# A change to a kernel

A Trainium2 kernel in Tile. Each change is traced through the code before it is run; then its result is given, and at the end why.

## The inputs

From the reference program:

~~~python
D_MODEL = 1024
BATCH = 1
SEQ = 256
DEPTH = 1
D_RNN = 1024
RNN_BLOCKS = 16
RNN_BW = D_RNN // RNN_BLOCKS
CONV_W = 4
LRU_C = 8.0
N_HEADS = 16
N_KV = 4
HEAD_DIM = 64
GROUP = N_HEADS // N_KV
WINDOW = 128
BLOCK_Q = 128
Q_DIM = N_HEADS * HEAD_DIM
KV_DIM = N_KV * HEAD_DIM
N_EXPERTS = 32
TOP_K = 4
D_FF = 1024
SWIGLU_LIMIT = 7.0
SWIGLU_ALPHA = 1.702
MOE_BLOCK = 128
EPS = 1e-6
SPLITS = (D_RNN, D_RNN, Q_DIM, KV_DIM, KV_DIM, D_MODEL, D_MODEL)
D_IN = sum(SPLITS)
DEPTH_2 = 2
GRID_W = 64
CTX_LEN = 256
CONV_CH = 512
CONV_WIDTH = 31
N_HEADS_2 = 8
V_DIM = 2 * HEAD_DIM
QK_W = N_HEADS_2 * 2 * HEAD_DIM
ATTN_W = N_HEADS_2 * V_DIM
Q_BLOCK = 128
ROPE_BASE = 10000.0
POOL_CH = 512
POOL_WINDOWS = (2, 4, 8, 16)
POOL_GROUP = POOL_CH // len(POOL_WINDOWS)
N_BRANCH = 3
D_FF_2 = -(-(8 * D_MODEL) // (3 * 256)) * 256
N_MOD = 6
COL_A = 0
COL_Q = COL_A + 2 * CONV_CH
COL_K = COL_Q + QK_W
COL_V = COL_K + QK_W
COL_P = COL_V + ATTN_W
COL_G = COL_P + POOL_CH
def setup_inputs(seed=0):
    out = dict(first_inputs(seed))
    for name, value in second_inputs(seed + 1).items():
        if name != "x":
            out[name + "_2"] = value
    return out
def setup_inputs(seed=0):
    import zlib
    import numpy as np
    out = dict(_drawn_inputs(seed))
    spreads = {}
    factors = {'norm_post_ffn': 3.899,
     'rg_b_a': 8.0,
     'rg_b_x': 8.0,
     'attn_sinks': 4.13,
     'router_b': 3.161,
     'moe_b1': 7.95,
     'moe_b2': 8.0,
     'g_pre_mix_2': 6.784,
     'g_post_mix_2': 7.201,
     'b_gate_2': 8.0,
     'conv_b_2': 8.0,
     'conv_ln_g_2': 8.0,
     'conv_ln_b_2': 8.0,
     'lam_q1_2': 8.0,
     'lam_k1_2': 8.0,
     'lam_q2_2': 4.056,
     'lam_k2_2': 4.667,
     'subln_g_2': 8.0,
     'g_pre_ffn_2': 5.383,
     'g_post_ffn_2': 7.511}
    for name, (base, spread) in spreads.items():
        noise = np.random.default_rng([zlib.crc32(name.encode()), seed]).standard_normal(out[name].shape)
        drawn = base * np.exp(spread * noise) if base else spread * noise
        out[name] = __import__('jax').numpy.asarray(drawn.astype(out[name].dtype))
    for name, factor in factors.items():
        out[name] = (out[name] * factor).astype(out[name].dtype)
    return out
~~~

## The kernel

This version passes the check below. Parts that the changes do not touch are left out, as marked.

~~~python
import math
from contextlib import ExitStack
import numpy as np
import concourse.bass as bass
import concourse.tile as tile
from concourse import mybir
F32 = mybir.dt.float32
F32R = mybir.dt.float32r
BF16 = mybir.dt.bfloat16
I32 = mybir.dt.int32
U32 = mybir.dt.uint32
AF = mybir.ActivationFunctionType
OP = mybir.AluOpType
AX = mybir.AxisListType
PSUM = bass.MemoryType.PSUM
EPS = 1e-6
NE = 32
# ... lines 18 to 27 left out
NEG = 1e30
HEADS = 16
CONVW = 31
WINS = (2, 4, 8, 16)
RAW = 6
RATIO_C = 0.36
START_B = 4
# ... lines 35 to 41 stand in the diff
def _fm(w):
    k, n = w.shape
    kt = k // 128
    c = 2048 // kt
# ... lines 46 to 52 left out
def _consts():
    ident = np.eye(128, dtype=np.float32)
# ... lines 55 to 57 left out
    dist = (t[:, None] + 128 - np.arange(256)[None, :]).astype(np.float32)
    dist = np.where((dist >= 0) & (dist < 128), dist, np.float32(NEG)).astype(np.float32)
    dist = np.concatenate([dist, dist[:, 128:]], axis=1)
# ... lines 61 to 82 left out
    key = np.broadcast_to(np.float32(NE - 1) - np.arange(NE, dtype=np.float32), (128, NE))
# ... lines 84 to 91 left out
    return np.ascontiguousarray(np.concatenate(list(parts.values()), axis=1).astype(np.float32)), off
# ... lines 93 to 134 left out
    rows, rw = {}, []
# ... lines 136 to 148 left out
        return np.repeat(b.reshape(3, 4, 1, 512), 32, axis=2).reshape(3, 128, 512)
# ... lines 150 to 185 left out
    for _ in gen:
# ... lines 187 to 198 left out
def drive(main, side, ratio):
    acc = 0.0
    for w in main:
        acc += ratio * w
        while acc >= 1.0:
            acc -= 1.0
            if next(side, None) is None:
                acc = 0.0
                break
class _Path:
    def __init__(self, k, dense, score, side):
        self.k, self.dense, self.score, self.side = k, dense, score, side
        self.nd = self.ns = 0
        self.later, self.rate = [], 8
        self.ahead, self.slots, self.wins = [], [], []
# ... lines 214 to 216 left out
    def pss(self):
        self.ns += 1
        return self.k.bank(self.score[self.ns % len(self.score)])
    def put(self, i, f):
        while len(self.slots) <= i:
            self.slots.append([])
        self.slots[i].append(f)
    def tick(self, n=1):
        for _ in range(min(n, len(self.slots))):
            for f in self.slots.pop(0):
                f()
    def spread(self, n=None):
        for _ in range(len(self.later) if n is None else min(n, len(self.later))):
# ... lines 230 to 232 left out
        for _ in range(min(WIN, len(self.wins))):
# ... lines 234 to 237 left out
    def pool(self, name, bufs=1):
        return self.k.tc.tile_pool(name=name, bufs=bufs, side=self.side, reuse_waits="tile")
class _Kernel:
    def __init__(self, tc, ctx, A, cols, rows, dbg=None):
        self.tc, self.nc, self.A = tc, tc.nc, A
        self.V, self.S, self.G, self.T = tc.nc.vector, tc.nc.scalar, tc.nc.gpsimd, tc.nc.tensor
        self.coff, self.roff = cols, rows
        self.dbg = dbg
        self.px = _Path(self, ["a"], ["b"], "left")
        self.pc = _Path(self, ["c"], ["c"], "right")
# ... lines 248 to 250 left out
        self.dp = ctx.enter_context(tc.tile_pool(name="dram", bufs=1, space=bass.MemoryType.DRAM))
        self.pp = ctx.enter_context(tc.tile_pool(name="ps", bufs=1, space=PSUM))
# ... lines 253 to 260 left out
        self.ident = self.cst(self.cp, "ident")
# ... lines 262 to 278 left out
    def pst(self):
        return self.bank("t")
# ... lines 281 to 302 left out
    def fm(self, p, src, act, kt, use):
        raw = self.raw(p, src)
        nf = 8 // kt
        ps = None
        for half in range(2):
            wh, wl = self.split(p, raw[:, half * 1024:(half + 1) * 1024])
            for ft in range(nf):
# ... lines 310 to 313 left out
                for k in range(kt):
                    w = slice((ft * kt + k) * 128, (ft * kt + k) * 128 + 128)
                    ah, al = act(k)
# ... lines 317 to 324 left out
    def tm(self, p, src, act, kt, use):
        raw = self.raw(p, src)
        hv = []
        for k0 in range(0, kt, 4):
            n = min(4, kt - k0)
            hv.append(self.split(p, raw[:, k0 * 256:(k0 + n) * 256], n * 256))
        ps = p.psd().rearrange("p (a n) -> p a n", a=2)
        for t in range(2):
            for k in range(kt):
                wh, wl = hv[k // 4]
                w = slice((k % 4) * 256, (k % 4) * 256 + 256)
                ah, al = act(k)
                ah, al = ah[:, t * 128:(t + 1) * 128], al[:, t * 128:(t + 1) * 128]
# ... lines 338 to 344 left out
    def tm2(self, p, srcs, act, kt, use):
# ... lines 346 to 352 left out
        for t in range(2):
            ps = p.psd()
            for c in range(2):
                o = ps[:, c * 256:(c + 1) * 256]
                for k in range(kt):
                    wh, wl = hv[c * nh + k // 4]
                    w = slice((k % 4) * 256, (k % 4) * 256 + 256)
                    ah, al = act(k)
                    ah, al = ah[:, t * 128:(t + 1) * 128], al[:, t * 128:(t + 1) * 128]
                    self.T.matmul(o, ah, wh[:, w], start=(k == 0), stop=False)
                    self.T.matmul(o, al, wh[:, w], start=False, stop=False)
                    self.T.matmul(o, ah, wl[:, w], start=False, stop=(k == kt - 1))
            use(t, ps)
        p.spread(2 * p.rate)
    def silu_cols(self, pool, c, n, name):
        t = pool.tile([128, n], F32, name=name + "t")
        s = pool.tile([128, n], F32, name=name + "s")
        self.S.activation(t, c, AF.Tanh, scale=0.5)
        self.V.scalar_tensor_tensor(s, t, 1.0, c, op0=OP.add, op1=OP.mult)
        self.V.tensor_scalar(s, s, 0.5, None, op0=OP.mult)
        return s
    def mod_group(self, st, wsrc, bsrc, post, g, gd, colT, parts, tag="c"):
        ps = self.bank(tag)
        for k in range(8):
            raw = self.load(wsrc[k * 128:(k + 1) * 128, g * 2048:(g + 1) * 2048])
            for j in range(4):
                self.T.matmul(ps[32 * j:32 * j + 32, :], st[:, k, :], raw[:, 512 * j:512 * (j + 1)],
                              start=(k == 0), stop=(k == 7), tile_position=(0, 32 * j))
# ... lines 381 to 385 left out
        if g:
            h = slice(64 * g - 64, 64 * g)
            gg = self.modp.tile([128, 512], F32, name="gpost", tag="gpost")
# ... lines 389 to 394 stand in the diff
        for ct, r in zip(colT, parts):
            self.V.tensor_copy(ct[:, g * 16:(g + 1) * 16].rearrange("p (j b) -> p b j", j=4), pt[:, :, :, r])
        yield 1
    def gain_row(self, pool, gd, j0, r, tag="grow"):
        g = pool.tile([128, 2048 if tag == "raw" else 1024], F32, name="grow", tag=tag, bufs=RAW if tag == "raw" else 1)[:, 0:1024]
        for jj in range(2):
            p = 32 * (j0 + jj) + r
            self.nc.sync.dma_start(g[:, jj * 512:(jj + 1) * 512], gd[p:p + 1, :].to_broadcast([128, 512]))
# ... lines 403 to 407 left out
    def rstd_to(self, r, ss, n, width):
        q = self.V.tensor_scalar(r, ss, 1.0 / width, EPS, op0=OP.mult, op1=OP.add)
        self.G.tensor_tensor(r, r, self.pw.to_broadcast([128, n]), op=OP.pow)
        return q
    def row_ss(self, pool, x, ss):
        sq = pool.tile([128, 1024], BF16, name="nsq", tag="nf", bufs=2)
        for a in range(2):
            self.S.activation(sq, x[:, a, :], AF.Square, accum_out=ss[:, a:a + 1])
    def pin(self, ins):
        return self.tc.keep_in_program_order(ins)
    def transposed(self, pool, x, r, use, tiles=(0, 1)):
        for a in tiles:
            dg = pool.tile([128, 128], F32, name="dg", tag="dg", bufs=2)
            self.dg = self.V.tensor_scalar(dg, self.ident, r[:, a:a + 1], None, op0=OP.mult)
            for k in range(0, 8, 4):
                pt = self.pst().rearrange("p (k t) -> p k t", k=4)
                for kk in range(4):
                    self.T.matmul(pt[:, kk], x[:, a, (k + kk) * 128:(k + kk + 1) * 128], dg, start=True, stop=True)
                use(a, k, pt)
    def norm_fm(self, pool, x, r, Ac, Bc, hh, hl, turn=None):
        fs = []
        def use(a, k, ps):
            f = pool.tile([128, 4, 128], F32, name="nf", tag="nf", bufs=2 if turn is None else 4)
            for kk in range(4):
                i = k + kk
                q = self.S.activation(f[:, kk], ps[:, kk], AF.Identity, bias=Bc[:, i:i + 1], scale=Ac[:, i:i + 1])
                if turn is not None:
                    self.pin(q)
            fs.append((a, k, f))
            if turn is None:
                split()
        def split():
            a, k, f = fs.pop(0)
            t = slice(a * 128, (a + 1) * 128)
            pin = self.pin if turn is not None else lambda i: i
# ... lines 443 to 452 left out
    def res_part(self, pool, st, j, y, G, src, a, sl, x, acc=False):
# ... lines 454 to 467 left out
        for i, _ in tiles:
            self.sq = self.S.activation(jk, y[:, i, sl], AF.Square, accum_out=st[:, i, 1, j:j + 1])
            self.V.scalar_tensor_tensor(jv, y[:, i, sl], 2.0, x[:, i, sl], op0=OP.mult, op1=OP.mult,
                                        accum_out=st[:, i, 2, j:j + 1])
    def res_end(self, pool, st, nj, y, x, a, ss, nr):
        V = self.V
# ... lines 474 to 483 left out
        for h in range(2):
            sl = slice(h * 512, (h + 1) * 512)
# ... lines 486 to 489 left out
    def block1(self, x, hook):
        nc, tc, A, V, S, G, T = self.nc, self.tc, self.A, self.V, self.S, self.G, self.T
        p = self.px
        modT = self.modT
        with ExitStack() as es:
# ... lines 495 to 536 left out
            yah = sp.tile([128, 8, 256], F32R, name="yah")
            yal = sp.tile([128, 8, 256], F32R, name="yal")
            with ExitStack() as es1:
                rp = es1.enter_context(p.pool("b1r"))
                tp = es1.enter_context(p.pool("b1rt", 2))
                rg = rp.tile([128, 2, 8, 128], F32, name="rg")
                nc.sync.dma_start(rg, A["rg"].rearrange("g p (k j) -> p g k j", k=8))
                hr = rp.tile([128, 8, 256], F32, name="hr")
                self.dist = self.cst(rp, "dist")
                self.sink = self.row(rp, "sink")
                bv = self.row(rp, "b_v")
                kz = rp.tile([128, 4, 256], F32, name="kz")
                vt = rp.tile([128, 2, 256], F32, name="vt")
                def xr(ch):
                    def use(_, ps):
                        k0 = ch * 2
                        xp = tp.tile([128, 2, 259], F32, name="xp", tag="xp", bufs=1)
                        G.memset(xp[:, :, 0:3], 0.0)
                        xc = tp.tile([128, 2, 256], F32, name="xc", tag="xc", bufs=1)
                        for f in range(2):
                            k = k0 + f
                            S.activation(xp[:, f, 3:259], ps[:, f], AF.Identity, bias=self.col("b_xr", k))
                            V.tensor_scalar(xc[:, f], xp[:, f, 0:256], self.col("cw1", k), self.col("cb1", k),
                                            op0=OP.mult, op1=OP.add)
                            for j in range(1, 4):
                                V.scalar_tensor_tensor(xc[:, f], xp[:, f, j:j + 256], self.col("cw1", j * 8 + k),
                                                       xc[:, f], op0=OP.mult, op1=OP.add)
                        tr = tp.tile([128, 2, 256], F32, name="tr", tag="tr", bufs=1)
# ... lines 565 to 571 stand in the diff
                                T.matmul(pg[:, g], rg[:, g, k, :], xc[:, f], start=True, stop=True)
                            S.activation(tr[:, f], pg[:, 0], AF.Tanh, bias=hba[:, k:k + 1], scale=0.5)
# ... lines 574 to 588 stand in the diff
                        k = ch * 2
                        z = tp.tile([128, 2, 256], F32, name="gz", tag="gz", bufs=1)
                        u = tp.tile([128, 2, 256], F32, name="gu", tag="gu", bufs=1)
                        for f in range(2):
                            S.activation(z[:, f], ps[:, f], AF.Identity, bias=self.col("b_gr", k + f))
                        S.activation(u, z, AF.Square)
                        V.tensor_scalar(u, u, 0.044715, 1.0, op0=OP.mult, op1=OP.add)
                        G.tensor_mul(u, u, z)
                        S.activation(u, u, AF.Tanh, scale=0.7978845608028654)
                        V.scalar_tensor_tensor(u, u, 1.0, z, op0=OP.add, op1=OP.mult)
                        V.scalar_tensor_tensor(u, u, 0.5, hr[:, k:k + 2, :], op0=OP.mult, op1=OP.mult)
                        S.activation(yrh[:, k:k + 2, :], u, AF.Copy)
                        V.tensor_sub(yrl[:, k:k + 2, :], u, yrh[:, k:k + 2, :].bitcast(F32))
                    self.fm(p, wi[4 + ch], act, 8, use)
                def kk(ch):
                    def use(_, ps):
                        for f in range(2):
                            kv = ch * 2 + f
                            S.activation(kz[:, kv, :], ps[:, f], AF.Identity, bias=self.col("b_k", kv))
                    self.fm(p, wi[12 + ch], act, 8, use)
                def vv():
                    self.tm(p, A["w_v1"][0], act, 8,
                            lambda ps: V.tensor_add(vt, ps, bv[:, None, :].to_broadcast([128, 2, 256])))
                def qq(ch):
                    def use(_, ps):
                        for f in range(2):
# ... lines 615 to 626 stand in the diff
            ml = mp.tile([128, 8, 256], F32R, name="ml")
            mix = sp.tile([128, 2, 1024], F32, name="mix", tag="yrh")
            st = mp.tile([128, 2, 3, 3], F32, name="rst")
            wo = A["w_o1"]
            for ch in range(4):
# ... lines 632 to 634 left out
                def gate(b):
                    def use(_, ps):
                        t = tp.tile([128, 2, 256], F32, name="tg", tag="tg")
                        for f in range(2):
                            S.activation(t[:, f], ps[:, f], AF.Tanh, bias=b[:, k + f:k + f + 1], scale=0.5)
                        ta.append(t)
                    return use
                def first(_, ps):
                    V.scalar_tensor_tensor(m, ta[0], 1.0, ps, op0=OP.add, op1=OP.mult)
                def second(_, ps):
                    V.scalar_tensor_tensor(ta[1], ta[1], 1.0, ps, op0=OP.add, op1=OP.mult)
                    V.tensor_add(m, m, ta[1])
                    S.activation(mh[:, k:k + 2, :], m, AF.Copy, scale=0.5)
# ... lines 648 to 655 left out
                self.fm(p, wo[4 + ch], _kt(yah, yal), 8, second)
                yield 1
            hook()
            g1 = self.gain_row(mp, self.modg, 0, 0)
            for ch in range(2):
                self.tm(p, A["w_out1"][ch], _kt(mh, ml), 8,
                        lambda ps, ch=ch: self.res_part(mp, st, ch, mix, g1, ps, None, slice(ch * 256, ch * 256 + 256), x))
                yield 1
            def last(a, ps):
                self.res_part(mp, st, 2, mix, g1, ps, a, slice(512, 1024), x)
                self.res_end(mp, st, 3, mix, x, a, self.ssx, self.nrx)
            self.tm2(p, [A["w_out1"][2], A["w_out1"][3]], _kt(mh, ml), 8, last)
            yield 2
        self.dump("x1", x)
    def heads1(self, at, f, qf, kz, vt, yah, yal):
# ... lines 671 to 718 stand in the diff
        p = self.px
        with ExitStack() as es:
            sp = es.enter_context(p.pool("moe"))
            A2 = sp.tile([128, 8], F32, name="A2")
            B2 = modT[:, 24:32]
            V.scalar_tensor_tensor(A2, modT[:, 32:40], 1.0, self.col("npf"), op0=OP.add, op1=OP.mult)
            b1 = sp.tile([128, 512], F32, name="b1")
            nc.sync.dma_start(b1, A["b1"])
            xn = sp.tile([128, 2, 1024], F32, name="xn2")
            acc = sp.tile([128, 2, 1024], F32, name="acc")
            posm = sp.tile([128, 2, NE], F32, name="posm")
            gate = sp.tile([128, 2, NE], F32, name="gate")
            cnt = sp.tile([128, NE], F32, name="cnt")
            iota = self.cst(sp, "iota")
            Sq = sp.tile([128, 4, NE], F32, name="Sq")
            idf = sp.tile([128, NE], F32, name="idf")
            ids = sp.tile([128, NE], I32, name="ids")
            base = sp.tile([128, NE], F32, name="base")
# ... lines 737 to 751 stand in the diff
                rk = self.cst(rp, "rank")
                rb = self.row(rp, "rb")
# ... lines 754 to 767 stand in the diff
                    V.max(v8, lg[:, a])
                    V.max_index(i8, v8, lg[:, a])
                    V.tensor_copy(f8, i8)
                    oh = rp.tile([128, 4, NE], F32, name="oh", tag="oh", bufs=2)
                    V.tensor_tensor(oh, iota[:, None, 0:NE].to_broadcast([128, 4, NE]),
                                    f8[:, 0:4, None].to_broadcast([128, 4, NE]), op=OP.is_equal)
# ... lines 774 to 799 stand in the diff
                T.matmul(pr[:, 0, 0:NE], rk[:, 36:37].to_broadcast([128, 128]), S4, start=True, stop=True)
                T.matmul(pr[:, 1, 0:NE], kcol[:, 2:3].to_broadcast([128, 128]), S4, start=True, stop=True)
                V.tensor_copy(idf, pr[:, 0, 0:NE])
                V.tensor_copy(ids, pr[:, 0, 0:NE])
                V.tensor_sub(cnt, pr[:, 1, 0:NE], rk[:, 69:101])
                V.tensor_copy(base, rk[:, 69:101])
                for a, (v8, oh) in enumerate(tops):
                    nm = rp.tile([128, 1], F32, name="nm", tag="nm")
                    sm = rp.tile([128, 1], F32, name="sm", tag="sm")
                    V.tensor_scalar(nm, v8[:, 0:1], -1.0, None, op0=OP.mult)
                    S.activation(v8[:, 0:4], v8[:, 0:4], AF.Exp, bias=nm, accum_out=sm)
                    V.reciprocal(sm, sm)
                    V.tensor_scalar(v8[:, 0:4], v8[:, 0:4], sm, None, op0=OP.mult)
                    V.tensor_tensor(oh, oh, v8[:, 0:4, None].to_broadcast([128, 4, NE]), op=OP.mult)
                    V.reduce_sum(gate[:, a], oh.rearrange("p j e -> p e j"), axis=AX.X)
                pt = self.pst().rearrange("p (i t) -> p i t", i=2)
                for a in range(2):
                    T.transpose(pt[0:NE, 0, a * 128:(a + 1) * 128], gate[:, a, :], self.ident)
                    T.transpose(pt[0:NE, 1, a * 128:(a + 1) * 128], posm[:, a, :], self.ident)
                V.tensor_copy(gT, pt[0:NE, 0])
                pT = rp.tile([NE, 256], F32, name="pT")
                V.tensor_copy(pT, pt[0:NE, 1])
                pr = self.pst().rearrange("p (a n) -> p a n", a=4)
                for a in range(2):
                    for i in range(2):
                        T.matmul(pr[:, 2 * i + a, 0:NE], (gT, pT)[i][:, a * 128:(a + 1) * 128], S4[0:NE], start=True, stop=True)
                V.tensor_copy(gate, pr[:, 0:2, 0:NE])
                V.tensor_copy(posm, pr[:, 2:4, 0:NE])
# ... lines 828 to 830 left out
            for i, c in enumerate((0, BLK)):
                V.tensor_scalar(ov[:, i], cnt, float(c), None, op0=OP.is_gt)
            nb = sp.tile([128, 1], F32, name="nb")
            V.reduce_sum(nb, ov, axis=AX.XY)
# ... lines 835 to 866 left out
    def moe_rest(self, x, g2):
        nc, tc, A, V, S, G, T = self.nc, self.tc, self.A, self.V, self.S, self.G, self.T
        xn, acc, posm, gate, rem, iota, b1, A2, B2, nbi, idf, base = self.moe_state
        p = self.px
        with self.moe_ctx as es:
# ... lines 872 to 874 left out
            with tc.For_i(0, n, 1):
# ... lines 876 to 882 left out
                one = tp.tile([128, NE], F32, name="oone")
                V.tensor_scalar(one, iota[:, 0:NE], ef, None, op0=OP.is_equal)
                tmp = tp.tile([128, 6, NE], F32, name="otmp")
# ... lines 886 to 917 left out
        V, S, T = self.V, self.S, self.T
# ... lines 919 to 929 left out
        pt = self.pst()[:, 0:256].rearrange("p (a n) -> p a n", a=2)
# ... lines 931 to 961 left out
    def experts(self, tp, rawp, es, rs, xg, b1, sel, ct, acc, mid=None, first=None):
        V, S, T, A = self.V, self.S, self.T, self.A
        n = len(es)
        parts = []
        for i, (_, o, m) in enumerate(rs):
# ... lines 967 to 972 left out
        for hf in range(2):
# ... lines 974 to 994 left out
            pt = self.pst()
# ... lines 996 to 1001 left out
        py = [self.bank("b") for _ in range(2)]
# ... lines 1003 to 1028 left out
    def layer(self, p, l, x, mod, own, end=None):
        nc, tc, A, V, S, G, T = self.nc, self.tc, self.A, self.V, self.S, self.G, self.T
# ... lines 1031 to 1034 left out
        with ExitStack() as es:
            sp = es.enter_context(p.pool(nm))
            lam2 = sp.tile([128, 2], F32, name="lam2")
            with p.pool(nm + "lam") as lp:
# ... lines 1039 to 1042 left out
                V.reduce_sum(lam2, lamt, axis=AX.X)
            S.activation(lam2, lam2, AF.Exp)
# ... lines 1045 to 1062 left out
            with ExitStack() as es2:
                hp = es2.enter_context(p.pool(nm + "h"))
                hh = hp.tile([128, 8, 256], F32R, name="hh2")
                hl = hp.tile([128, 8, 256], F32R, name="hl2")
                with p.pool(nm + "n") as np_:
# ... lines 1068 to 1074 stand in the diff
                    if l == 1:
                        self.holds = [(self.dg, self.sq)] * HOLD
                yield 1
                def end1(a, y):
                    if not own and a == 0:
                        self.res_end(sp, st, 3, y, x, a, ss, nr)
                y, xs = yield from self.mixer(c, _kt(hh, hl), sp, mod["g"], r, st, x, end1)
            tp = es.enter_context(p.pool(nm + "t"))
            if own:
                xs = tp.tile([128, 2, 1024], F32, name="xc2")
                nc.gpsimd.dma_start(xs, x)
                for a in range(2):
                    self.res_end(tp, st, 3, y, xs, a, None, None)
                self.row_ss(tp, xs, ss)
# ... lines 1089 to 1093 left out
            with ExitStack() as es2:
# ... lines 1095 to 1097 left out
                with p.pool(nm + "m") as np_:
                    if own:
                        self.norm_fm(np_, xs, nr, Ax[:, 1], mT[:, 24:32], hh, hl)
                    else:
                        self.norm_fm(np_, xs, nr, Ax[:, 1], mT[:, 24:32], hh, hl,
# ... lines 1103 to 1115 left out
    def ctx_kv(self, p, l, x, mod):
        A, V, S = self.A, self.V, self.S
        wi = A["w_in2"][l]
        mT = mod["T"][1]
        with p.pool(f"kv{l}") as hp:
# ... lines 1121 to 1124 left out
            with p.pool(f"kvn{l}") as np_:
                xs = np_.tile([128, 2, 1024], F32, name="xc3")
# ... lines 1127 to 1146 left out
        A, V, S, T = self.A, self.V, self.S, self.T
# ... lines 1148 to 1154 left out
                    al = hp.tile([128, 2, 256], F32R, name="al", tag="al", bufs=5)
# ... lines 1156 to 1172 left out
                    def use(ps):
                        d = y[:, :, ci * 256:(ci + 1) * 256]
                        if kg == 0:
                            S.activation(d, ps, AF.Copy)
                        elif kg == 1:
                            V.tensor_add(d, d, ps)
                        else:
                            self.res_part(hp, st, ci, y, g, ps, None, slice(ci * 256, ci * 256 + 256), xr, True)
# ... lines 1181 to 1192 left out
        V, T, G = self.V, self.T, self.G
        ps = self.pst()[:, 0:256]
        T.matmul(ps, self.rot, z, start=True, stop=True)
# ... lines 1196 to 1200 left out
        nc, tc, A, V, S, G, T = self.nc, self.tc, self.A, self.V, self.S, self.G, self.T
# ... lines 1202 to 1218 left out
                def use(_, ps):
                    t = tp.tile([128, 2, 256], F32, name="tg", tag="tg", bufs=bufs)
                    for f in range(2):
                        i = j * 8 + ch * 2 + f
                        S.activation(t[:, f], ps[:, f], AF.Tanh, bias=hbg[:, i:i + 1], scale=0.5)
                    ta[ch] = t
# ... lines 1225 to 1228 left out
                kv = sp.tile([128, 4 * nb, 512], F32, name="kv", tag="my")
# ... lines 1230 to 1375 left out
        V, S, T = self.V, self.S, self.T
# ... lines 1377 to 1382 left out
        def scores(b):
            if b == 0:
                start()
            rd = s["rd"]
            m = tp.tile([128, 2], F32, name="m2", tag="m2")
            d = tp.tile([128, 2], F32, name="d2", tag="d2")
            e = [tp.tile([128, nk], F32, name=f"p2{i}", tag=f"p2{i}") for i in range(2)]
            if nk == 256:
                ps = p.pss().rearrange("p (i t) -> p i t", i=2)
                for i in range(2):
                    T.matmul(ps[:, i], q[:, i, b * 128:(b + 1) * 128], kT, start=True, stop=True)
                V.tensor_reduce(m, ps, axis=AX.X, op=OP.max, negate=True)
                src = [ps[:, 0], ps[:, 1]]
            else:
                src = []
                for i in range(2):
                    src.append(p.pss())
                    h = slice(64 * i, 64 * i + 64)
                    T.matmul(src[i], q[h, b * 128:(b + 1) * 128], kT[h], start=True, stop=True, tile_position=(64 * i, 0))
                for i in range(2):
                    V.tensor_reduce(m[:, i:i + 1], src[i], axis=AX.X, op=OP.max, negate=True)
            for i in range(2):
                S.activation(e[i], src[i], AF.Exp, bias=m[:, i:i + 1], accum_out=d[:, i:i + 1])
            V.reciprocal(rd[:, b], d)
            V.tensor_scalar(m[:, 0:1], rd[:, b, 1:2], d[:, 0:1], nlam, op0=OP.mult, op1=OP.mult)
            V.scalar_tensor_tensor(e[0], e[1], m[:, 0:1], e[0], op0=OP.mult, op1=OP.add)
            s["e", b] = e[0]
        def turned(b):
            pt = self.pst()
            e = s["e", b]
            for j in range(nkt):
                T.transpose(pt[:, j * 128:(j + 1) * 128], e[:, j * 128:(j + 1) * 128], self.ident)
            s["a", b] = tp.tile([128, nk], F32, name="aT2", tag="aT2")
            S.activation(s["a", b], pt[:, 0:nk], AF.Copy)
        def values(b):
            if b == 0:
                s["po"] = self.pst()
            po, aT = s["po"], s["a", b]
            for j in range(nkt):
                T.matmul(po[:, b * 128:(b + 1) * 128], aT[:, j * 128:(j + 1) * 128], v[:, j, f * 128:(f + 1) * 128],
                         start=(j == 0), stop=(j == nkt - 1))
            if b == 0:
                return
            rd, ss = s["rd"], s["ss"]
            sq = tp.tile([128, 128], BF16, name="sq2", tag="sq2", bufs=1)
            for b in range(2):
                S.activation(sq, po[:, b * 128:(b + 1) * 128], AF.Square, scale=rd[:, b, 0:1], accum_out=ss[:, b:b + 1])
            r = self.rstd(tp, ss, 2, 128, "r2")
            V.tensor_mul(r, r, rd[:, :, 0])
            s["o"] = tp.tile([128, 2, 128], F32, name="o2", tag="o2", bufs=2)
            for b in range(2):
                S.activation(s["o"][:, b], po[:, b * 128:(b + 1) * 128], AF.Copy, scale=r[:, b:b + 1])
# ... lines 1435 to 1440 left out
    def conv2(self, c, i, act, w, cp, tp, gp=None):
        A, V, S, G = self.A, self.V, self.S, self.G
# ... lines 1443 to 1467 left out
        V, S, T = self.V, self.S, self.T
        l, p, hln = c["l"], c["p"], c["hln"]
        p.spread()
        one = cp.tile([128, 1], F32, name="ones2")
        V.memset(one, 1.0 / 512)
        ones = one.to_broadcast([128, 128])
        ps = p.pss()[:, 0:256]
# ... lines 1475 to 1478 left out
        ps = p.pss()[:, 0:256]
# ... lines 1480 to 1484 left out
        S.activation(r, ps, AF.Sqrt, bias=self.eps)
# ... lines 1486 to 1497 left out
    def pool2(self, c, act, cp, tp=None):
        nc, A, V, S, G, T = self.nc, self.A, self.V, self.S, self.G, self.T
# ... lines 1500 to 1513 left out
        for i in range(2):
            def use(_, ps, i=i):
                p0 = cp.tile([128, 2, 272], F32, name="pp", tag="pp", bufs=2)
                G.memset(p0[:, :, 0:8], 0.0)
                G.memset(p0[:, :, 264:272], 0.0)
                S.activation(p0[:, :, 8:264], ps, AF.Copy)
                for f in range(2):
                    g = i * 2 + f
                    w = WINS[g]
                    d = cp.tile([128, 256], F32, name="pd", tag="pd", bufs=4)
                    ds.append(d)
                    st = dict(r=p0[:, f], n=272, s=1)
                    def add(st=st):
                        r2 = cp.tile([128, 272], F32, name="pr", tag="pr", bufs=2)
                        st["n"] -= st["s"]
                        n, s = st["n"], st["s"]
                        self.pin(G.tensor_add(r2[:, 0:n], st["r"][:, 0:n], st["r"][:, s:s + n]))
                        st["r"], st["s"] = r2, s * 2
                    def mean(st=st, d=d, g=g, o=8 - w // 2, f=f):
                        self.pin(G.tensor_mul(d, st["r"][:, o:o + 256], ci[:, g]))
                        fs[g] = lambda: V.tensor_sub(d, d, p0[:, f, 8:264])
                    s = 1
                    while s < w:
                        p.wins.append(add)
                        s *= 2
                    p.wins.append(mean)
# ... lines 1540 to 1548 left out
    def mods(self, st, l, w, gd, T, parts, gs=(0, 1, 2)):
        for g in gs:
            yield from self.mod_group(st, w, self.A["bmod"][l], self.A["post"][l], g, gd, T, parts)
    def run(self, out):
        nc, A, V = self.nc, self.A, self.V
# ... lines 1554 to 1562 left out
        V.tensor_copy(st1, s1[:, :, None].to_broadcast([128, 8, 32]))
        st2 = cp.tile([128, 8, 32], F32, name="st2")
        s2 = self.silu_cols(cp, self.col("c2"), 8, "s2")
        V.tensor_copy(st2[:, :, 0:16], s2[:, :, None].to_broadcast([128, 8, 16]))
        s3 = self.silu_cols(cp, self.col("cc2"), 8, "s3")
        V.tensor_copy(st2[:, :, 16:32], s3[:, :, None].to_broadcast([128, 8, 16]))
        mods = []
        for l in range(2):
            mods.append(dict(g=dp.tile([128, 512], F32, name=f"mg{l}"),
# ... lines 1572 to 1576 left out
        with self.px.pool("modp", 1) as self.modp:
# ... lines 1578 to 1580 left out
                yield from mod_steps(0)
            side = side_a()
            xcd = dp.tile([128, 2, 1024], F32, name="xcd")
            cside = _Steps(self.layer(self.pc, 0, ctx, mods[0], True, end=xcd), CTX_STEPS - REST)
# ... lines 1585 to 1591 stand in the diff
        cside.limit = CTX_STEPS
        self.prefetch(self.pc, [A["w_f2b"][0][i] for i in range(4 - REST, 4)])
        self.prefetch(self.px, [A["w_in2"][0][ch] for ch in PRE_C])
        self.moe_rest(x, g2)
        drain(cside)
        def side_c():
            yield from mod_steps(1)
            yield from self.ctx_kv(self.pc, 1, xcd, mods[1])
        with self.px.pool("modp2", 1) as self.modp:
            side = side_c()
            main = self.layer(self.px, 0, x, mods[0], False)
# ... lines 1603 to 1605 left out
            drive(main, side, RATIO_C)
            drain(side)
        self.px.score = ["b", "c"]
        drain(self.layer(self.px, 1, x, mods[1], False, end=out.rearrange("o (a p) d -> p (o a) d", p=128)))
# ... lines 1610 to 1623 left out
~~~

## The check

Each version is built for the chip and then run in the instruction-level simulator with its race detector on. The run must end, and the outputs must be finite and agree with the reference within bounds. A version can fail by a data race, a semaphore race, a deadlock, NaN or inf, wrong values, a read of memory that it has not written, or a refusal by the build. The simulator fills memory that was never written with NaN and refuses most reads of bytes that still belong to an earlier tile. Tile gives a tile its slot at its first write; tiles of one tag take their slots in the order in which the code first writes them, while other ready work may be reordered; a deadlock over slots is found when the kernel is built.

## Change 1, to the kernel above

~~~diff
--- before.py
+++ after.py
@@ -35,7 +35,12 @@
 PRE_C = (8,)
 HOLD = 4
 WIN = 2
+MY = False
+RATIO_A = 1.2
+XTRA = 0
 NJ = (2, 1)
+XR = (1, 2)
+Q1 = ((0, 2, 3), (1, 4, 5))
 PINT = False
 CTX_STEPS = 78
 REST = 4
@@ -389,6 +394,8 @@
             self.nc.sync.dma_start(gg[h], post[h])
             self.V.tensor_mul(gg[h], gg[h], dst[h])
             self.nc.gpsimd.dma_start(gd[h], gg[h])
+        if MY:
+            yield 1
         pt = self.pst().rearrange("p (b j r) -> p b j r", b=4, j=4)
         for i in range(4):
             self.T.transpose(pt[:, i].rearrange("p j r -> p (j r)"), dst[:, i * 128:(i + 1) * 128], self.ident)
@@ -565,7 +572,7 @@
                         ti = tp.tile([128, 2, 256], F32, name="ti", tag="ti", bufs=1)
                         al = tp.tile([128, 2, 256], F32, name="al", tag="al", bufs=1)
                         th = tp.tile([128, 2, 256], F32, name="th", tag="th", bufs=1)
-                        for f in range(2):
+                        def gates(f):
                             k = k0 + f
                             pg = self.pst().rearrange("p (g t) -> p g t", g=2)
                             for g in range(2):
@@ -574,15 +581,19 @@
                             S.activation(ti[:, f], pg[:, 1], AF.Tanh, bias=hbx[:, k:k + 1], scale=0.5)
                             S.activation(al[:, f], tr[:, f], AF.Exp, bias=n4[:, k:k + 1], scale=n4[:, k:k + 1])
                             S.activation(th[:, f], tr[:, f], AF.Tanh, bias=p4[:, k:k + 1], scale=p4[:, k:k + 1])
-                        V.tensor_scalar(tr, th, 1.0, None, op0=OP.add)
-                        V.reciprocal(tr, tr)
-                        G.tensor_mul(th, th, tr)
-                        S.activation(th, th, AF.Sqrt, scale=0.5)
-                        G.memset(th[:, :, 0:1], 0.5)
-                        V.scalar_tensor_tensor(ti, ti, 1.0, xc, op0=OP.add, op1=OP.mult)
-                        G.tensor_mul(ti, ti, th)
-                        for f in range(2):
-                            V.tensor_tensor_scan(hr[:, k0 + f, :], al[:, f], ti[:, f], 0.0, OP.mult, OP.add)
+                        def scan():
+                            V.tensor_scalar(tr, th, 1.0, None, op0=OP.add)
+                            V.reciprocal(tr, tr)
+                            G.tensor_mul(th, th, tr)
+                            S.activation(th, th, AF.Sqrt, scale=0.5)
+                            G.memset(th[:, :, 0:1], 0.5)
+                            V.scalar_tensor_tensor(ti, ti, 1.0, xc, op0=OP.add, op1=OP.mult)
+                            G.tensor_mul(ti, ti, th)
+                            for f in range(2):
+                                V.tensor_tensor_scan(hr[:, k0 + f, :], al[:, f], ti[:, f], 0.0, OP.mult, OP.add)
+                        p.put(XR[0], lambda: gates(0))
+                        p.put(XR[1], lambda: gates(1))
+                        p.put(XR[1], scan)
                     self.fm(p, wi[ch], act, 8, use)
                 def gr(ch):
                     def use(_, ps):
@@ -615,12 +626,15 @@
                             k = ch * 2 + f
                             qf = tp.tile([128, 256], F32, name="qf", tag="qf")
                             V.tensor_scalar(qf, ps[:, f], self.col("b_q", k), 0.125, op0=OP.add, op1=OP.mult)
-                            self.heads1(tp, k, qf, kz, vt, yah, yal)
+                            for i, g in zip(Q1[f], self.heads1(tp, k, qf, kz, vt, yah, yal)):
+                                p.put(i, g)
                     self.fm(p, wi[8 + ch], act, 8, use)
                 for f, a in ((kk, 0), (xr, 0), (kk, 1), (xr, 1), (vv, None), (xr, 2), (qq, 0), (xr, 3), (qq, 1),
                              (gr, 0), (qq, 2), (gr, 1), (qq, 3), (gr, 2), (gr, 3)):
                     f() if a is None else f(a)
                     yield 1
+                while p.slots:
+                    p.tick()
             mp = es.enter_context(p.pool("b1m"))
             tp = es.enter_context(p.pool("b1mt", 2))
             mh = mp.tile([128, 8, 256], F32R, name="mh")
@@ -671,48 +685,55 @@
         V, S, T, G = self.V, self.S, self.T, self.G
         kv = f // 2
         s = at.tile([128, 2, 384], F32, name="s1", tag="s1")
-        ps2 = [self.px.pss() for _ in range(2)]
-        for o, q, n in ((0, 128, 256), (256, 0, 128)):
+        sl = (slice(0, 256), slice(256, 384))
+        d = at.tile([128, 2, 2], F32, name="d1", tag="d1")
+        pTs = []
+        def scores():
+            ps2 = [self.px.pss() for _ in range(2)]
+            for o, q, n in ((0, 128, 256), (256, 0, 128)):
+                for hb, ps in enumerate(ps2):
+                    r = slice(64 * hb, 64 * hb + 64)
+                    T.matmul(ps[:, o:o + n], qf[r, q:q + 128], kz[r, kv, 0:n], start=True, stop=True, tile_position=(64 * hb, 0))
             for hb, ps in enumerate(ps2):
-                r = slice(64 * hb, 64 * hb + 64)
-                T.matmul(ps[:, o:o + n], qf[r, q:q + 128], kz[r, kv, 0:n], start=True, stop=True, tile_position=(64 * hb, 0))
-        for hb, ps in enumerate(ps2):
-            h = 2 * f + hb
-            V.scalar_tensor_tensor(s[:, hb], self.dist, -(2.0 ** (-8.0 * (h + 1) / HEADS)), ps[:, 0:384],
-                                   op0=OP.mult, op1=OP.add)
-        m = at.tile([128, 2, 2], F32, name="m1", tag="m1")
-        V.reduce_max(m[:, 0], s[:, :, 0:256], axis=AX.X)
-        V.reduce_max(m[:, 1], s[:, :, 256:384], axis=AX.X)
-        sk = self.sink[:, None, 2 * f:2 * f + 2].to_broadcast([128, 2, 2])
-        V.tensor_tensor(m, m, sk, op=OP.max)
-        V.tensor_scalar(m, m, -1.0, None, op0=OP.mult)
-        d = at.tile([128, 2, 2], F32, name="d1", tag="d1")
-        ek = at.tile([128, 2, 2], F32, name="ek1", tag="ek1")
-        V.tensor_add(ek, m, sk)
-        S.activation(ek, ek, AF.Exp)
-        sl = (slice(0, 256), slice(256, 384))
-        for b in range(2):
+                h = 2 * f + hb
+                V.scalar_tensor_tensor(s[:, hb], self.dist, -(2.0 ** (-8.0 * (h + 1) / HEADS)), ps[:, 0:384],
+                                       op0=OP.mult, op1=OP.add)
+            m = at.tile([128, 2, 2], F32, name="m1", tag="m1")
+            V.reduce_max(m[:, 0], s[:, :, 0:256], axis=AX.X)
+            V.reduce_max(m[:, 1], s[:, :, 256:384], axis=AX.X)
+            sk = self.sink[:, None, 2 * f:2 * f + 2].to_broadcast([128, 2, 2])
+            V.tensor_tensor(m, m, sk, op=OP.max)
+            V.tensor_scalar(m, m, -1.0, None, op0=OP.mult)
+            ek = at.tile([128, 2, 2], F32, name="ek1", tag="ek1")
+            V.tensor_add(ek, m, sk)
+            S.activation(ek, ek, AF.Exp)
+            for b in range(2):
+                for hb in range(2):
+                    S.activation(s[:, hb, sl[b]], s[:, hb, sl[b]], AF.Exp, bias=m[:, b, hb:hb + 1],
+                                 accum_out=d[:, b, hb:hb + 1])
+            V.tensor_add(d, d, ek)
+            V.reciprocal(d, d)
+        def turned():
             for hb in range(2):
-                S.activation(s[:, hb, sl[b]], s[:, hb, sl[b]], AF.Exp, bias=m[:, b, hb:hb + 1],
-                             accum_out=d[:, b, hb:hb + 1])
-        V.tensor_add(d, d, ek)
-        V.reciprocal(d, d)
-        py = self.pst()
-        for hb in range(2):
-            pt = self.pst()
-            for b in range(2):
-                V.tensor_scalar(s[:, hb, sl[b]], s[:, hb, sl[b]], d[:, b, hb:hb + 1], None, op0=OP.mult)
-            for i in range(3):
-                T.transpose(pt[:, i * 128:(i + 1) * 128], s[:, hb, i * 128:(i + 1) * 128], self.ident)
-            pT = at.tile([128, 384], F32, name="pT1", tag="pT1")
-            S.activation(pT, pt[:, 0:384], AF.Copy)
-            o = py[hb * 64:(hb + 1) * 64]
-            vs = slice(kv * 64, (kv + 1) * 64)
-            T.matmul(o[:, 0:128], vt[:, 0, vs], pT[:, 256:384], start=True, stop=True, tile_position=(0, hb * 64))
-            T.matmul(o[:, 128:256], vt[:, 0, vs], pT[:, 0:128], start=True, stop=False, tile_position=(0, hb * 64))
-            T.matmul(o[:, 128:256], vt[:, 1, vs], pT[:, 128:256], start=False, stop=True, tile_position=(0, hb * 64))
-        S.activation(yah[:, f, :], py[:, 0:256], AF.Copy)
-        V.tensor_sub(yal[:, f, :], py[:, 0:256], yah[:, f, :].bitcast(F32))
+                pt = self.pst()
+                for b in range(2):
+                    V.tensor_scalar(s[:, hb, sl[b]], s[:, hb, sl[b]], d[:, b, hb:hb + 1], None, op0=OP.mult)
+                for i in range(3):
+                    T.transpose(pt[:, i * 128:(i + 1) * 128], s[:, hb, i * 128:(i + 1) * 128], self.ident)
+                pT = at.tile([128, 384], F32, name="pT1", tag="pT1")
+                S.activation(pT, pt[:, 0:384], AF.Copy)
+                pTs.append(pT)
+        def values():
+            py = self.pst()
+            for hb, pT in enumerate(pTs):
+                o = py[hb * 64:(hb + 1) * 64]
+                vs = slice(kv * 64, (kv + 1) * 64)
+                T.matmul(o[:, 0:128], vt[:, 0, vs], pT[:, 256:384], start=True, stop=True, tile_position=(0, hb * 64))
+                T.matmul(o[:, 128:256], vt[:, 0, vs], pT[:, 0:128], start=True, stop=False, tile_position=(0, hb * 64))
+                T.matmul(o[:, 128:256], vt[:, 1, vs], pT[:, 128:256], start=False, stop=True, tile_position=(0, hb * 64))
+            S.activation(yah[:, f, :], py[:, 0:256], AF.Copy)
+            V.tensor_sub(yal[:, f, :], py[:, 0:256], yah[:, f, :].bitcast(F32))
+        return scores, turned, values
     def moe(self, x):
         nc, tc, A, V, S, G, T = self.nc, self.tc, self.A, self.V, self.S, self.G, self.T
         modT = self.modT
@@ -737,15 +758,6 @@
             gT = sp.tile([NE, 256], F32, name="gT")
             with p.pool("rt") as rp:
                 r = self.nrx
-                hT = rp.tile([128, 8, 256], F32, name="hT")
-                def use(a, k, ps):
-                    for kk in range(4):
-                        i = k + kk
-                        S.activation(hT[:, i, a * 128:(a + 1) * 128], ps[:, kk], AF.Identity, bias=B2[:, i:i + 1],
-                                     scale=A2[:, i:i + 1])
-                self.transposed(rp, x, r, use)
-                for a in range(2):
-                    V.tensor_scalar(xn[:, a], x[:, a], r[:, a:a + 1], None, op0=OP.mult)
                 rw = rp.tile([128, 8, NE], F32, name="rw")
                 nc.sync.dma_start(rw, A["rw"].rearrange("p (k e) -> p k e", k=8))
                 low = self.cst(rp, "lower")
@@ -754,14 +766,25 @@
                 lg = rp.tile([128, 2, NE], F32, name="lg")
                 mask = rp.tile([128, 2, NE], F32, name="mask")
                 one = rp.tile([128, 1], F32, name="ones")
-                V.memset(one, 1.0)
+                G.memset(one, 1.0)
                 ones = one.to_broadcast([128, 128])
+                ps = self.pst()
+                for k in range(8):
+                    T.matmul(ps[:, 0:NE], B2[:, k:k + 1].to_broadcast([128, 128]), rw[:, k, :], start=(k == 0), stop=(k == 7))
+                V.tensor_add(rb, ps[:, 0:NE], rb)
+                G.tensor_tensor(rw, rw, A2[:, :, None].to_broadcast([128, 8, NE]), op=OP.mult)
+                xT = rp.tile([128, 8, 256], F32, name="xT")
                 tops = []
                 for a in range(2):
+                    for k in range(0, 8, 4):
+                        pt = self.pst().rearrange("p (k t) -> p k t", k=4)
+                        for kk in range(4):
+                            T.transpose(pt[:, kk], x[:, a, (k + kk) * 128:(k + kk + 1) * 128], self.ident)
+                        S.activation(xT[:, k:k + 4, a * 128:(a + 1) * 128], pt, AF.Copy)
                     ps = p.pss()
                     for k in range(8):
-                        T.matmul(ps[:, 0:NE], hT[:, k, a * 128:(a + 1) * 128], rw[:, k, :], start=(k == 0), stop=(k == 7))
-                    V.tensor_add(lg[:, a], ps[:, 0:NE], rb)
+                        T.matmul(ps[:, 0:NE], xT[:, k, a * 128:(a + 1) * 128], rw[:, k, :], start=(k == 0), stop=(k == 7))
+                    V.scalar_tensor_tensor(lg[:, a], ps[:, 0:NE], r[:, a:a + 1], rb, op0=OP.mult, op1=OP.add)
                     v8 = rp.tile([128, 8], F32, name="v8", tag="v8", bufs=2)
                     i8 = rp.tile([128, 8], U32, name="i8", tag="i8")
                     f8 = rp.tile([128, 8], F32, name="f8", tag="f8")
@@ -774,26 +797,24 @@
                     V.reduce_sum(mask[:, a], oh.rearrange("p j e -> p e j"), axis=AX.X)
                     tops.append((v8, oh))
                 pc = self.pst().rearrange("p (a n) -> p a n", a=4)
+                T.matmul(pc[:, 2, 0:NE], ones, mask[:, 0], start=True, stop=False)
+                T.matmul(pc[:, 2, 0:NE], ones, mask[:, 1], start=False, stop=True)
                 T.matmul(pc[:, 0, 0:NE], low, mask[:, 0], start=True, stop=True)
                 T.matmul(pc[:, 1, 0:NE], low, mask[:, 1], start=True, stop=False)
                 T.matmul(pc[:, 1, 0:NE], ones, mask[:, 0], start=False, stop=True)
-                T.matmul(pc[:, 2, 0:NE], ones, mask[:, 0], start=True, stop=False)
-                T.matmul(pc[:, 2, 0:NE], ones, mask[:, 1], start=False, stop=True)
                 V.tensor_copy(cnt, pc[:, 2, 0:NE])
-                V.scalar_tensor_tensor(posm, pc[:, 0:2, 0:NE], 1.0, mask, op0=OP.add, op1=OP.mult)
-                V.tensor_scalar(posm, posm, -1.0, None, op0=OP.add)
                 key = rp.tile([128, NE], F32, name="key")
                 tmp = rp.tile([128, NE], F32, name="ktmp")
                 kcol = rp.tile([128, 3], F32, name="kcol")
                 V.scalar_tensor_tensor(key, cnt, float(NE), rk[:, 37:69], op0=OP.mult, op1=OP.add)
-                V.tensor_mul(tmp, key, rk[:, 0:32])
-                V.reduce_sum(kcol[:, 0:1], tmp, axis=AX.X)
-                V.tensor_scalar(tmp, key, kcol[:, 0:1], None, op0=OP.is_gt)
-                V.reduce_sum(kcol[:, 1:2], tmp, axis=AX.X)
-                V.tensor_mul(tmp, cnt, self.ident[:, 0:NE])
-                V.reduce_sum(kcol[:, 2:3], tmp, axis=AX.X)
+                V.scalar_tensor_tensor(tmp, key, 1.0, rk[:, 0:32], op0=OP.mult, op1=OP.mult, accum_out=kcol[:, 0:1])
+                V.scalar_tensor_tensor(tmp, key, kcol[:, 0:1], one.to_broadcast([128, NE]), op0=OP.is_gt, op1=OP.mult,
+                                       accum_out=kcol[:, 1:2])
                 S4 = rp.tile([128, NE], F32, name="S4")
                 V.tensor_scalar(S4, iota[:, 0:NE], kcol[:, 1:2], None, op0=OP.is_equal)
+                V.scalar_tensor_tensor(tmp, cnt, 1.0, self.ident[:, 0:NE], op0=OP.mult, op1=OP.mult, accum_out=kcol[:, 2:3])
+                V.scalar_tensor_tensor(posm, pc[:, 0:2, 0:NE], 1.0, mask, op0=OP.add, op1=OP.mult)
+                V.tensor_scalar(posm, posm, -1.0, None, op0=OP.add)
                 for i in range(4):
                     V.tensor_scalar(Sq[:, i, :], S4, rk[:, 32 + i:33 + i], None, op0=OP.mult)
                 pr = self.pst().rearrange("p (a n) -> p a n", a=4)
@@ -1068,7 +1089,7 @@
                     xs = x
                     if own:
                         xs = sp.tile([128, 2, 1024], F32, name="xc1", tag="my")
-                        nc.gpsimd.dma_start(xs, x)
+                        self.pin(nc.gpsimd.dma_start(xs, x))
                         self.row_ss(np_, xs, ss)
                         self.rstd_to(nr, ss, 2, 1024)
                     self.norm_fm(np_, xs, nr, Ax[:, 0], mT[:, 0:8], hh, hl)
@@ -1585,7 +1606,7 @@
             def hook():
                 drain(side)
                 next(cside)
-            drive(self.block1(x, hook), side, 1.3)
+            drive(self.block1(x, hook), side, RATIO_A)
         drive(self.moe(x), cside, 1.0)
         drain(cside)
         g2 = self.gain_row(self.rawp, self.modg, 2, 0, "raw")
~~~

### Trace

1. The hunks, in order.
 - Constants: MY, RATIO_A, XTRA, XR and Q1.
 - `mod_group`: an optional `yield 1` under `if MY`.
 - `xr`: the gate loop becomes `gates(f)` and the tail becomes `scan()`, both queued with `p.put`. Tags xc, tr, ti, al and th (bufs=1), the "t" PSUM bank and `hr` are involved.
 - `qq`: `heads1` now returns three closures, queued at Q1 slots. A drain loop ends the stage.
 - `heads1`: split into `scores`, `turned`, `values`. Tags s1, d1, m1, ek1, pT1; banks "b" and "t"; `yah`/`yal`.
 - `moe`, first hunk: `hT`, its `use`, the `transposed` call and the two-trip write of `xn` are removed.
 - `moe`, second hunk: `one` is set on GpSimd; a shift product goes into `rb`; `rw` is scaled in place; `xT` replaces `hT`; logits use `scalar_tensor_tensor`.
 - `moe`, third hunk: the `pc` matmuls are reordered, product-and-sum pairs become `accum_out`, `posm` moves later.
 - `layer`: the `xc1` load is pinned.
 - `run`: RATIO_A replaces 1.3.

2. Constants, `mod_group` and `run`. MY is False, so the yield never happens. RATIO_A is 1.2 against 1.3; `drive` only changes how often the side generator advances, and `hook` drains `side` before `gain_row`. Nothing is left unissued.

3. `xr` closures. Could `lambda: gates(0)` pick up a later chunk's tiles? `gates`, `scan`, `k0`, `xc`, `tr` and the rest are locals of one call of `use`, so each call has its own. The puts give slot 1: gates(0); slot 2: gates(1), then scan. `scan` follows both gates within slot 2, so `th` and `ti` are whole when it reads them.

4. Does a delayed scan reach `hr` before `gr` reads it? The calls of `tick` inside `fm` lie in left-out lines. Taking one tick per `fm` as the low case: xr(3) is followed by qq(1), gr(0), qq(2), so its scan is popped by the third later tick, ahead of gr(3). gr(0) reads chunk 0, queued seven calls earlier. The bufs=1 tags may then make a new `xc` wait for a reader issued later, but nothing here is pinned, and other ready work may pass it. No cycle is visible in printed lines.

5. `heads1` slots. f=0 uses (0, 2, 3), f=1 uses (1, 4, 5). One pair issues scores0, scores1, turned0, values0, turned1, values1. `pT1` gets two tiles in turned0, read in values0 before turned1 asks for more; the pool has two. `d` and `s` are written in `scores` and read in `turned` of the same call. `pTs` is filled before `values` enumerates it. The matmul row pairs and columns are those of the old code: q columns 128:256 against keys 0:256 at 0, then q 0:128 at 256. `vt` is made by `vv` before qq(0). `py` is now taken after the two `pt`, so fewer "t" tiles are held together.

6. Are late closures issued after `tp` closes? `while p.slots: p.tick()` stands inside `with ExitStack() as es1`, so all are issued with the pools open, and `yah` and `yal` are complete before `mp` work reads them. Closed.

7. Router algebra. The old logits were (A2·r·x + B2)·rw + rb. The new ones are r·(x·(A2·rw)) + (B2·rw + rb). `T.matmul(ps[:, 0:NE], B2[:, k:k + 1].to_broadcast([128, 128]), rw[:, k, :]` gives every output row the sum over features, and `V.tensor_add(rb, ps[:, 0:NE], rb)` has one PSUM input. The in-place `G.tensor_tensor(rw, rw, A2...)` touches only SBUF and follows the matmuls that read the unscaled `rw`; Tile keeps that write-after-read. r is per token, and tokens lie on the output partitions, so `r[:, a:a + 1]` is the right scalar. The values agree.

8. `pc`: the group on column block 2 is finished before block 0 starts. The Trainium skill's PSUM page says `first_mm` clears the bank's bits, not data, so block 2's finished sums survive; block 1's `start=False` matmul immediately follows its own start. No two groups are open together. `kcol[:, 0:1]` is written before the comparison, column 1 before `S4`, column 2 before the `kcol[:, 2:3]` matmul. `one` is set once and never changed.

9. Removed block: who read its products? `hT` was read only by the logit matmuls, now served by `xT`, written for token block a by two copies of four chunks before the eight matmuls of that a. The other product is `xn`. Before the change: `V.tensor_scalar(xn[:, a], x[:, a], r[:, a:a + 1], None, op0=OP.mult)` for a = 0 and 1, covering all of [128, 2, 1024].

10. Who writes `xn` now? Its allocation stays: `xn = sp.tile([128, 2, 1024], F32, name="xn2")`. Every added line of the two `moe` hunks was checked: writes go to `one`, `rb`, `rw`, `xT`, `lg`, `tmp`, `kcol`, `posm`, PSUM. None names `xn`. No printed unchanged line writes it either: of the tiles of `sp`, 754 to 827 write `gate`, `posm`, `cnt`, `idf`, `ids`, `base`, `Sq`, `gT`. Could 828 to 830 write it? `ov` has to be made there, since the next printed line uses it, and a second full write of `xn` would have made the removed one pointless. No printed line supports such a write.

11. Is `xn` still read? `moe_rest` unpacks `xn, acc, posm, gate, rem, ... = self.moe_state`, unchanged, and the expert path takes gathered tokens `xg`, with A2 and B2 in the same tuple to finish the norm. `xn` is the only carrier of normalised tokens handed over; the gather lines themselves are left out. The tile gets its slot at its first write, and now has none before it is read. The read therefore meets a tile without bytes, or SBUF never written or left from an earlier tile.

12. The `xc1` load pin keeps one GpSimd-issued DMA in program order on its engine; its source `x` is ready before it is issued, and no wait on a later pinned instruction shows.

13. Weighing. Slots, algebra and PSUM order hold on the printed lines. The missing producer of `xn` does not depend on schedule: both token blocks lose their only printed write while the handover to the experts remains. It would be met as a read of unwritten memory, before any NaN could travel to an output. The forecast is a failure of that kind; the only doubt is the unprinted lines.

Verdict before the run: it reads memory that it has not written, or goes out of bounds (chance of passing: 7 in 100).

### Result

The version read memory that it had not written, or went out of bounds.

~~~text
RuntimeError: Attempt to read data for sbuf tensor xn2_3535 (id: 434) accessed memory that's potentially conflicting with
  - gpost_2810 (line 393, 
~~~

## Trying a fix

Steps 9 to 11 found this fault. The tensor `xn2_3535` is the tile `xn`, named "xn2", read with no printed write left; `gpost_2810`, from the line 393 of the message, is the `gg` tile of `mod_group`, whose earlier bytes lie there. The repair must supply both halves of `xn`, scaled by `r`.

~~~diff
--- before.py
+++ after.py
@@ -774,4 +774,6 @@
                 V.tensor_add(rb, ps[:, 0:NE], rb)
                 G.tensor_tensor(rw, rw, A2[:, :, None].to_broadcast([128, 8, NE]), op=OP.mult)
+                for a in range(2):
+                    V.tensor_scalar(xn[:, a], x[:, a], r[:, a:a + 1], None, op0=OP.mult)
                 xT = rp.tile([128, 8, 256], F32, name="xT")
                 tops = []
~~~

The two writes cover all of [128, 2, 1024] with the normalised tokens that the experts had before, and `r` and `x` are ready there, since the logits use both. The write gives `xn` its slot and its wait on the older tile. No tile is added, so space is unchanged. The remaining risk is a second fault hidden behind this one, in the delayed closures or over slots, or a left-out line that relied on the old order. Chance of passing: 85 in 100.

The patched version passed the check.

The run confirms that the missing write of `xn` was the fault and that no second one was hidden behind it, though the patched version was not run on a chip. The patch cures the fault by supplying the values. It keeps the rest of the change and gives up one part, the removal of the two writes of `xn` from the routing stage. A later point in `moe`, before the first read of `xn`, should also serve.

## Why change 1 failed

The check's own text decides the case: most reads of bytes that still belong to an earlier tile are refused, and a tile gets its slot at its first write. Before the change, the two-trip `V.tensor_scalar` gave the tile both its slot and its values before the handover.

A chip would be harmed too: by the code, the read would return whatever those bytes hold instead of normalised tokens. This was not run.

The trace in hindsight. The forecast was right. Steps 9 and 10 decided it: the removed block had two products, and only `hT` was replaced. The result settles the doubt about the unprinted lines, since the patched version adds nothing but the write of `xn`.

Step 4 takes one tick per `fm` as its low case, and the tick calls are in left-out lines, so that part rests on a guess. Step 10's denial of a write of `xn` in lines 828 to 830 and the reader in step 11 also rested partly on left-out lines; the write that step 9 quotes is printed in full. Step 10 does not weigh lines 835 to 866, which are left out too and could have held a write of `xn`; the result shows that no such write came before the refused read.

One count in step 4 needs correcting: by the printed list `gr` of chunk 0 comes eight calls after `xr` of chunk 0, with seven calls between them, so "queued seven calls earlier" is one short. The argument does not depend on it.

To carry over. When a change removes a block that made several tiles, list every tile that the block wrote and find, for each one still allocated or handed on, the line that now writes it before its first read.
